# A change to a kernel

A Trainium2 kernel in raw Bass. Each change is traced through the code before it is run; then its result is given, and at the end why.

## The inputs

From the reference program:

~~~python
D_MODEL = 1024
BATCH = 1
SEQ = 256
DEPTH = 1
DEC_BATCH = 8
DEC_SEQ = 4
PAST_LEN = 256
PAGE_SIZE = 128
HEAD_DIM = 64
DSA_GROUPS = ((128, 1), (512, 4), (2048, 16))
DSA_HEADS = 4
DSA_BLOCK = 128
MOBA_HEADS = 4
MOBA_BLOCK = 256
MOBA_TOPK = 3
MOBA_Q_CHUNK = 64
ROT_DIM = HEAD_DIM // 4
ROPE_THETA = 500000.0
D_FF = -(-8 * D_MODEL // (3 * 256)) * 256
N_DSA_GROUPS = len(DSA_GROUPS)
DSA_WIDTH = N_DSA_GROUPS * DSA_HEADS * HEAD_DIM
DSA_OUT = DSA_HEADS * HEAD_DIM
MOBA_WIDTH = MOBA_HEADS * HEAD_DIM
W_IN_SPLITS = [DSA_WIDTH, 2 * DSA_WIDTH, 3 * DSA_WIDTH, 3 * DSA_WIDTH + MOBA_WIDTH,
               3 * DSA_WIDTH + 2 * MOBA_WIDTH, 3 * DSA_WIDTH + 3 * MOBA_WIDTH,
               3 * DSA_WIDTH + 3 * MOBA_WIDTH + D_MODEL]
W_IN_COLS = 3 * DSA_WIDTH + 3 * MOBA_WIDTH + 2 * D_MODEL
LN_EPS = 1e-5
ALPHA = (2 * DEPTH) ** 0.25
BETA = (8 * DEPTH) ** -0.25
kernel_name = "dilated_moba_gated_deepnorm_decoder_step"
_drawn_inputs = setup_inputs
def setup_inputs(seed: int = 0) -> dict:
    key = jax.random.key(seed)
    ks = jax.random.split(key, 24)
    f32 = jnp.float32
    nrm = lambda k, shape, s: jax.random.normal(k, shape, f32) * s
    n_pages = PAST_LEN // PAGE_SIZE
    n_used = DEC_BATCH * n_pages
    n_phys = n_used + max(1, n_used // 4)
    page_table = jax.random.permutation(ks[0], n_phys)[:n_used].reshape(DEC_BATCH, n_pages).astype(jnp.int32)
    lw = [min(w, PAST_LEN) for w, _ in DSA_GROUPS]
    return {
        'x_prompt': nrm(ks[1], (BATCH, SEQ, D_MODEL), 1.0),
        'x_sample': nrm(ks[2], (DEC_BATCH, DEC_SEQ, D_MODEL), 1.0),
        'cache_kv_a0': nrm(ks[3], (DEPTH, DEC_BATCH, lw[0], 2, DSA_HEADS, HEAD_DIM), 1.0),
        'cache_kv_a1': nrm(ks[4], (DEPTH, DEC_BATCH, lw[1], 2, DSA_HEADS, HEAD_DIM), 1.0),
        'cache_kv_a2': nrm(ks[5], (DEPTH, DEC_BATCH, lw[2], 2, DSA_HEADS, HEAD_DIM), 1.0),
        'cache_kv_b': nrm(ks[6], (DEPTH, n_phys, PAGE_SIZE, 2, MOBA_HEADS, HEAD_DIM), 1.0),
        'page_table': page_table,
        'c_prompt': nrm(ks[7], (BATCH, D_MODEL), 1.0),
        'c_sample': nrm(ks[8], (DEC_BATCH, D_MODEL), 1.0),
        'w_ada': nrm(ks[9], (DEPTH, D_MODEL, 6 * D_MODEL), 0.5 * D_MODEL ** -0.5),
        'b_ada': nrm(ks[10], (DEPTH, 6 * D_MODEL), 0.02),
        'w_in': nrm(ks[11], (DEPTH, D_MODEL, W_IN_COLS), D_MODEL ** -0.5),
        'w_pa': nrm(ks[12], (DEPTH, DSA_OUT, D_MODEL), DSA_OUT ** -0.5),
        'w_pb': nrm(ks[13], (DEPTH, MOBA_WIDTH, D_MODEL), MOBA_WIDTH ** -0.5),
        'w_o': nrm(ks[14], (DEPTH, D_MODEL, D_MODEL), BETA * D_MODEL ** -0.5),
        'ln1_g': 1.0 + nrm(ks[15], (DEPTH, D_MODEL), 0.02),
        'ln1_b': nrm(ks[16], (DEPTH, D_MODEL), 0.02),
        'w_up': nrm(ks[17], (DEPTH, D_MODEL, 2 * D_FF), D_MODEL ** -0.5),
        'w_down': nrm(ks[18], (DEPTH, D_FF, D_MODEL), BETA * D_FF ** -0.5),
        'ln2_g': 1.0 + nrm(ks[19], (DEPTH, D_MODEL), 0.02),
        'ln2_b': nrm(ks[20], (DEPTH, D_MODEL), 0.02),
    }
def setup_inputs(seed=0):
    import zlib
    import numpy as np
    out = dict(_drawn_inputs(seed))
    spreads = {}
    factors = {'cache_kv_b': 6.395, 'ln1_g': 7.707, 'ln1_b': 7.771, 'ln2_g': 8.014, 'ln2_b': 8.339}
    for name, (base, spread) in spreads.items():
        noise = np.random.default_rng([zlib.crc32(name.encode()), seed]).standard_normal(out[name].shape)
        drawn = base * np.exp(spread * noise) if base else spread * noise
        out[name] = __import__('jax').numpy.asarray(drawn.astype(out[name].dtype))
    for name, factor in factors.items():
        out[name] = (out[name] * factor).astype(out[name].dtype)
    return out
~~~

## The kernel

This version passes the check below. Parts that the changes do not touch are left out, as marked.

~~~python
import math
from contextlib import ExitStack
import concourse.bass as bass
from concourse import mybir
from concourse.alu_op_type import AluOpType as ALU
F32 = mybir.dt.float32
F32R = mybir.dt.float32r
ACT = mybir.ActivationFunctionType
D = 1024
KT = D // 128
PROMPT = 256
DEC_B, DEC_T = 8, 4
SAMPLE = DEC_B * DEC_T
TOK = PROMPT + SAMPLE
# ... lines 15 to 17 left out
E = 64
ROT = E // 4
THETA = 500000.0
D_FF = -(-8 * D // (3 * 256)) * 256
FT = D_FF // 128
# ... lines 23 to 27 left out
SCALE = E ** -0.5
NEG = -1.0e30
RAW = 3
SPLIT = 4
# ... lines 32 to 37 left out
ADA2 = WO0 + 4
UP0 = ADA2 + 2
DOWN0 = UP0 + 22
# ... lines 41 to 67 left out
    b, _, t = row_of(np.arange(128))
# ... lines 69 to 83 left out
C_MS = 256 + 2 * TOK
# ... lines 85 to 88 left out
C_EPS = C_MB0 + 128
C_SELM = C_EPS + 1
C_SEL = C_SELM + 8
C_END = C_SEL + SAMPLE
# ... lines 93 to 119 left out
class Count:
    def __init__(self, sem):
        self.sem, self.n = sem, 0
    def up(self, ins):
        ins.then_inc(self.sem, 1)
        self.n = self.n + 1
# ... lines 126 to 136 left out
    return sum(len(heads) for _, _, heads in UNITS[:u])
def keys_of(u):
    br, t, _ = UNITS[u]
# ... lines 140 to 142 left out
def build(nc, x_prompt, x_sample, cache_a, cache_rows, cache_b, page_table, c_prompt, c_sample, w_ada, b_ada, w_in,
# ... lines 144 to 148 left out
    def sb(name, shape, dt=F32, offset=None):
        size = 4
        for n in shape[1:]:
            size *= n
        if offset is None:
            offset = at[0]
            at[0] += (size + 31) // 32 * 32
        return nc.alloc_sbuf_tensor_at(name, list(shape), dt, offset=offset), offset
    xT, _ = sb("xT", [128, KT, TOK])
    act_hi, _ = sb("act_hi", [128, KT, TOK], F32R)
    act_lo, _ = sb("act_lo", [128, KT, TOK], F32R)
    raw, _ = sb("raw", [128, RAW, 2048])
    w_hi, _ = sb("w_hi", [128, SPLIT, 1024], F32R)
    w_lo, _ = sb("w_lo", [128, SPLIT, 1024], F32R)
    cst, _ = sb("cst", [128, C_END])
    qkvg, o_qkvg = sb("qkvg", [128, 32, TOK])
    kvin, _ = sb("kvin", [128, 2, 6, 256])
# ... lines 166 to 169 left out
    o_tokens, _ = sb("o_tokens", [128, 2, 2, 256])
    mod, _ = sb("mod", [128, 48, 9])
    rowbuf, _ = sb("rowbuf", [18, 3, 256])
    mod_t, _ = sb("mod_t", [128, 8, 9])
    c_hl, _ = sb("c_hl", [128, KT, 18], F32R)
    small, _ = sb("small", [128, 128])
    rows, _ = sb("rows", [64, 128])
    pages, _ = sb("pages", [1, DEC_B * N_PAGES], mybir.dt.int32)
    x_tok, _ = sb("x_tok", [128, 3, D], F32, o_tok)
    s_msk, _ = sb("s_msk", [128, 832], F32, o_tmp)
    s_prb, _ = sb("s_prb", [128, 832], F32, o_tmp + 832 * 4)
    s_prbT, _ = sb("s_prbT", [128, 10, 128], F32, o_qz)
    msk, _ = sb("msk", [128, 768], F32, o_tmp)
    prb, _ = sb("prb", [128, 2, 768], F32, o_tmp + 768 * 4)
    prbT, _ = sb("prbT", [128, 2, 768], F32, o_tmp + 3 * 768 * 4)
    oT_hi, _ = sb("oT_hi", [128, 4, TOK], F32R, o_kT)
    oT_lo, _ = sb("oT_lo", [128, 4, TOK], F32R, o_qz)
    assert 4 * TOK <= 2 * 832 and 4 * TOK <= 4 * 2 * 4 * 48
    f_hi, _ = sb("f_hi", [128, FT, TOK], F32R, o_qkvg)
    f_lo, _ = sb("f_lo", [128, FT, TOK], F32R, o_qkvg + FT * TOK * 4)
    assert o_qkvg + 2 * FT * TOK * 4 <= o_tok
    ln_rows, _ = sb("ln_rows", [128, 2, D], F32, o_tok)
    y_tok, _ = sb("y_tok", [128, 3, D], F32, o_tok + 2 * D * 4)
    silu_t, _ = sb("silu_t", [128, 2, TOK], F32, o_tmp)
    f_t, _ = sb("f_t", [128, 2, TOK], F32, o_tmp + 2 * TOK * 4)
    rstd, _ = sb("rstd", [128, TOK], F32, o_tmp + 4 * TOK * 4)
    h_t, _ = sb("h_t", [128, 2, TOK], F32, o_tmp + 5 * TOK * 4)
    k_more, _ = sb("k_more", [128, 2, 6, 256], F32, o_tmp)
    v_more, _ = sb("v_more", [128, 6, 256], F32, o_kT)
    o_masked, _ = sb("o_masked", [128, 2, 512], F32, o_qkvg + 8 * TOK * 4)
    gated, _ = sb("gated", [128, 4, TOK], F32, o_tmp)
    shift, _ = sb("shift", [128, TOK], F32, o_tmp)
    off_mean, _ = sb("off_mean", [128, TOK], F32, o_tmp + TOK * 4)
    off_sq, _ = sb("off_sq", [128, TOK], F32, o_tmp + 2 * TOK * 4)
    h2_t, _ = sb("h2_t", [128, KT, TOK], F32, o_qkvg + 16 * TOK * 4)
    rope_t, _ = sb("rope_t", [128, 2, TOK], F32, o_tmp)
# ... lines 206 to 212 stand in the diff
    psum = nc.alloc_psum_tensor("psum", [128, 8, 512], F32)
    def sem(name):
        return nc.alloc_semaphore(name)
    const_in, x_in, c_in, rows_in, pages_in = sem("const_in"), sem("x_in"), sem("c_in"), sem("rows_in"), sem("pages_in")
    ln_rows_in = sem("ln_rows_in")
    raw_in = [sem(f"raw_in{i}") for i in range(RAW)]
    kv_in = [sem(f"kv_in{i}") for i in range(KV_PLACES)]
    tables_in, moved, masked_s, sel_done, ln1_ready = (sem(n) for n in ("tables_in", "moved", "masked_s", "sel_done", "ln1_ready"))
    stored, y_stored = sem("stored"), sem("y_stored")
    hi_ready, lo_ready, half_used = sem("hi_ready"), sem("lo_ready"), sem("half_used")
    acc_free = [sem("acc_free0"), sem("acc_free1")]
    turned_c, turned_rows, turned_x = sem("turned_c"), sem("turned_rows"), sem("turned_x")
    c_silu, c_hi, c_ready = sem("c_silu"), sem("c_hi"), sem("c_ready")
    x_ready_act, x_ready_dve = sem("x_ready_act"), sem("x_ready_dve")
    rows_ready = sem("rows_ready")
    ada_done, ada_row, ada_turned, ada_mod = sem("ada_done"), sem("ada_row"), sem("ada_turned"), sem("ada_mod")
    h_ready, h_hi, h_lo = sem("h_ready"), sem("h_hi"), sem("h_lo")
    evicted, sin_done, cos_done, roped = sem("evicted"), sem("sin_done"), sem("cos_done"), sem("roped")
    x_scaled = sem("x_scaled")
    qz_zero, qz_ready = sem("qz_zero"), sem("qz_ready")
    tok_turned, v_tok, k_tok = sem("tok_turned"), sem("v_tok"), sem("k_tok")
    kt_turned, kt_x, kt_y, scored_s = sem("kt_turned"), sem("kt_x"), sem("kt_y"), sem("scored_s")
    max_s, exp_s, prob_s = sem("max_s"), sem("exp_s"), sem("prob_s")
    probT_turned, probT_s, pv_s = sem("probT_turned"), sem("probT_s"), sem("pv_s")
    scored, maxed, exped, turned, prbT_a, prbT_b, pv_done, o_ready = (sem(n) for n in (
        "scored", "maxed", "exped", "turned", "prbT_a", "prbT_b", "pv_done", "o_ready"))
    oT_turned, oT_h, oT_l = sem("oT_turned"), sem("oT_h"), sem("oT_l")
    gate_ready = sem("gate_ready")
    pab_done, gated_ready, merged, merged_hi, merged_lo = (sem(n) for n in (
        "pab_done", "gated_ready", "merged", "merged_hi", "merged_lo"))
    z_ready, shift_done, shift_ready, shifted, squared = (sem(n) for n in (
# ... lines 244 to 253 stand in the diff
    def halves_of(n):
        if isinstance(n, int) and n >= DOWN0:
            c = n - DOWN0
            return 2 * DOWN0 + 11 * (c // 6) + 2 * (c % 6)
        return 2 * n
    def raw_need(n, slot):
# ... lines 260 to 283 left out
        place, _ = kv_place(b, kind)
# ... lines 285 to 289 left out
    def split_hi(act, nb, slot4, rslot, hh, need, by_rows=False):
        act.wait_ge(raw_in[rslot], need)
        if not isinstance(nb, int) or nb >= SPLIT:
            act.wait_ge(half_used, nb - SPLIT + 1)
        nc.scalar.activation(part(w_hi, slot4, by_rows), raw_half(rslot, hh, by_rows), ACT.Copy).then_inc(hi_ready, 1)
    def split_lo(dve, nb, slot4, rslot, hh, by_rows=False):
        dve.wait_ge(hi_ready, nb + 1)
        nc.vector.tensor_tensor(part(w_lo, slot4, by_rows), raw_half(rslot, hh, by_rows),
                                part(w_hi, slot4, by_rows).bitcast(F32), ALU.subtract).then_inc(lo_ready, 1)
    def halves(first, last):
        out = []
        for n in range(first, last):
            by_rows = PAB0 <= n < WO0 or n >= DOWN0
            for hh in range(1 if n >= DOWN0 and (n - DOWN0) % 6 == 5 else 2):
                nb = halves_of(n) + hh
                out.append((nb, nb % SPLIT, n % RAW, hh, by_rows, raw_need(n, n % RAW)))
        return out
    ALL = {h[0]: h for h in halves(0, DOWN0 + 12)}
    LAST = max(ALL)
    def hi_static(act, nb):
        if nb in ALL:
            _, s, r, hh, by, need = ALL[nb]
            split_hi(act, nb, s, r, hh, need, by)
    def lo_static(dve, nb):
        if nb in ALL:
# ... lines 315 to 320 stand in the diff
    def _(sp):
        sp.dma_start(cst[:, 0:C_COS], const[:, 0:C_COS]).then_inc(const_in, 16)
        sp.dma_start(ctok[0:1, :], c_prompt).then_inc(c_in, 16)
        sp.dma_start(ctok[1:9, :], c_sample).then_inc(c_in, 16)
        sp.dma_start(rows[0:48, :], b_ada.rearrange("a (j p) -> (a j) p", p=128)).then_inc(rows_in, 16)
        sp.dma_start(rows[48:56, :], ln1_g.rearrange("a (j p) -> (a j) p", p=128)).then_inc(rows_in, 16)
        sp.dma_start(rows[56:64, :], ln1_b.rearrange("a (j p) -> (a j) p", p=128)).then_inc(rows_in, 16)
        sp.dma_start(pages[:], page_table.rearrange("b n -> (b n)").unsqueeze(0)).then_inc(pages_in, 16)
        def load(n, slot, src, dst, first_use):
            if not first_use:
                sp.wait_ge(lo_ready, halves_of(n - RAW + 1))
            sp.dma_start(dst, src).then_inc(raw_in[slot], 16)
        for n in range(MIX0):
            load(n, n % RAW, w_ada_v[:, :, 256 * n:256 * n + 256], raw8(n % RAW), n < RAW)
            if n == 3:
                sp.dma_start(x_tok[:, 0:2, :], x_prompt.rearrange("a (t p) d -> p (a t) d", p=128)).then_inc(x_in, 16)
                sp.dma_start(x_tok[0:SAMPLE, 2, :], x_sample.rearrange("b t d -> (b t) d")).then_inc(x_in, 16)
        sp.dma_start(cst[:, C_COS:C_END], const[:, C_COS:C_END]).then_inc(tables_in, 16)
        with sp.Fori(0, MIX_TRIPS) as i:
            for k in range(6):
                col = sp.snap((i * 3 + (k // 2 if k % 2 == 0 else N_ADA0 + k // 2)) * 256)
                sp.wait_ge(lo_ready, i * 12 + 2 * (MIX0 + k - RAW + 1))
                sp.sem_inc(sp_past, 1)
                src = (w_in_v if k % 2 == 0 else w_ada_v)[:, :, bass.ds(col, 256)]
                sp.dma_start(raw8((MIX0 + k) % RAW), src).then_inc(raw_in[(MIX0 + k) % RAW], 16)
        def load_kv(b, kind):
            dst, s = kv_tile(b, kind), kv_in[kv_place(b, kind)[0]]
            sp.dma_start(dst[:, 0, :], cache_a[0][b, :, kind, :]).then_inc(s, 16)
            sp.dma_start(dst[:, 1:3, :], cache_a[1][b, :, kind, :].rearrange("(n p) c -> p n c", p=128)).then_inc(s, 16)
            src = cache_a[2][b, :, kind, :].rearrange("(g r) c -> g r c", r=16)[:, 0:4, :]
# ... lines 351 to 382 left out
        for b in range(2):
            sp.wait_ge(kt_turned, 2 * (4 + b) + 2)
            load_kv(b, 1)
        load_static(GATE0 + 5)
        sp.wait_ge(scored_s, 2 * DEC_B)
        load_kv(2, 1)
        load_static(GATE0 + 6)
        for b in range(3, DEC_B):
            sp.wait_ge(pv_s, b - 2)
# ... lines 392 to 395 left out
        with sp.Fori(0, UP_TRIPS) as i:
            for k in range(6):
                n = UP0 + k
                col = sp.snap((i * 3 + k // 2) * 256 + (D_FF if k % 2 == 0 else 0))
                sp.wait_ge(lo_ready, i * 12 + 2 * (n - RAW + 1))
                sp.sem_inc(sp_past, 1)
                sp.dma_start(raw8(n % RAW), w_up_v[:, :, bass.ds(col, 256)]).then_inc(raw_in[n % RAW], 16)
        for n in range(UP0 + 6 * UP_TRIPS, DOWN0):
# ... lines 404 to 406 left out
        for n in range(DOWN0, DOWN0 + 12):
            c, hcol = (n - DOWN0) % 6, (n - DOWN0) // 6
            nk = min(4, FT - 4 * c)
            dst = raw[:, n % RAW, 0:512 * nk].rearrange("p (k n) -> p k n", k=nk)
            load(n, n % RAW, w_down_v[:, 4 * c:4 * c + nk, 512 * hcol:512 * hcol + 512], dst, False)
# ... lines 412 to 417 stand in the diff
        sp.wait_ge(stored, 16 * N_POOL_STORES)
        sp.wait_ge(moved, 16 * 3 * DEC_B)
    def mm3(out, hi_l, lo_l, hi_r, lo_r, start, stop):
        nc.tensor.matmul(out, hi_l, hi_r, start=start, stop=False, skip_group_check=True)
        nc.tensor.matmul(out, hi_l, lo_r, start=False, stop=False, skip_group_check=True)
        return nc.tensor.matmul(out, lo_l, hi_r, start=False, stop=stop, skip_group_check=True)
    def unit_mm(pe, nb, slot, bank, rhs_ready=None, before=0):
        pe.wait_ge(lo_ready, nb + 1)
        wh, wl = part(w_hi, slot, False), part(w_lo, slot, False)
        for k in range(KT):
            if rhs_ready is not None:
                pe.wait_ge(rhs_ready, before + k + 1)
            mm = mm3(psum[:, bank, 0:TOK], wh[:, k, :], wl[:, k, :], act_hi[:, k, :], act_lo[:, k, :], k == 0, k == KT - 1)
        mm.then_inc(half_used, 1)
    def ada_mm(pe, nb, slot, bank, hh):
        pe.wait_ge(lo_ready, nb + 1)
        wh, wl = part(w_hi, slot, False), part(w_lo, slot, False)
        out = psum[0:18, bank, 128 * hh:128 * hh + 128]
        for k in range(KT):
            nc.tensor.matmul(out, c_hl[:, k, :], wh[:, k, :], start=(k == 0), stop=False, skip_group_check=True)
            mm = nc.tensor.matmul(out, c_hl[:, k, :], wl[:, k, :], start=False, stop=(k == KT - 1), skip_group_check=True)
        mm.then_inc(half_used, 1)
# ... lines 440 to 449 left out
    def _(pe):
# ... lines 451 to 576 left out
        def prompt_scores(u):
# ... lines 578 to 581 left out
            for i, h in enumerate(heads):
                p0, c0 = E * (h % 2), 512 * i
# ... lines 584 to 650 left out
        def ada_static(a, chunk, bank):
            for hh in range(2):
                nb = 2 * chunk + hh
                ada_mm(pe, nb, nb % SPLIT, bank, hh)
# ... lines 655 to 659 left out
        for h in range(4):
            nb = 2 * PAB0 + h
            pe.wait_ge(lo_ready, nb + 1)
# ... lines 663 to 666 left out
            wh, wl = w_hi[:, nb % SPLIT, :], w_lo[:, nb % SPLIT, :]
            for m in range(4):
# ... lines 669 to 673 left out
                for k in range(2):
                    c = 512 * k + 128 * m
                    mm = mm3(psum[:, PAB_BANK[m], 0:TOK], wh[:, c:c + 128], wl[:, c:c + 128],
                             oT_hi[:, 2 * (h % 2) + k, :], oT_lo[:, 2 * (h % 2) + k, :], k == 0, k == 1)
                mm.then_inc(half_used if m == 3 else pab_done, 1)
            if h == 0:
# ... lines 680 to 686 stand in the diff
            ones_mm(3, xT, m, n == 0, n == KT - 1)
            mm = ones_mm(6, qkvg[:, 8:16, :], m, n == 0, n == KT - 1)
            if n == KT - 1:
                mm.then_inc(sums_done, 1)
# ... lines 691 to 708 stand in the diff
        ada_turn(pe, 23, 5, 23 % 3)
        def up_pair(j, first=False):
            for q in range(4):
                nb = j * 4 + (2 * UP0 + q)
                if q < 2 and first:
                    pe.wait_ge(z_ready, KT)
                elif q < 2:
# ... lines 716 to 721 left out
        up_pair(0, True)
        up_pair(1)
        up_pair(2)
        with pe.Fori(1, UP_TRIPS) as i:
            for k in range(UP_PAIRS):
                up_pair(i * 3 + k)
# ... lines 728 to 764 stand in the diff
        nc.scalar.activation(c_t[:], psum[:, 0, 0:72].rearrange("p (k c) -> p k c", c=9), ACT.Silu).then_inc(c_silu, 1)
        act.wait_ge(c_silu, 1)
        nc.scalar.activation(c_hl[:, :, 0:9], c_t[:], ACT.Copy).then_inc(c_hi, 1)
        for nb in range(AHEAD):
            hi_static(act, nb)
        def ada_rows(a, bank, slot, used):
            act.wait_ge(half_used, used)
            nc.scalar.activation(rowbuf[:, slot, :], psum[0:18, bank, 0:256], ACT.Copy).then_inc(ada_row, 1)
        for a in range(N_ADA0):
            hi_static(act, 2 * a + AHEAD)
            ada_rows(a, 5 + a % 3, a % 3, 2 * a + 2)
            hi_static(act, 2 * a + 1 + AHEAD)
            if a == 5:
                for j in range(2):
                    act.wait_ge(turned_x, j + 1)
                    nc.scalar.activation(xT[:, 4 * j:4 * j + 4, 0:128], psum[:, 1 + j, :].rearrange("p (k c) -> p k c", c=128),
                                         ACT.Copy).then_inc(x_ready_act, 1)
        for k in range(KT):
            act.wait_ge(h_ready, k + 1)
            nc.scalar.activation(act_hi[:, k, :], qkvg[:, k, :], ACT.Copy).then_inc(h_hi, 1)
        def mix(i, kinds):
            for k in range(6):
                nb0 = i * 12 + 2 * (MIX0 + k)
                for hh in range(2):
                    nb = nb0 + hh
                    if k % 2 == 0 and kinds[k // 2]:
                        act.wait_ge(half_used, nb + 1)
# ... lines 792 to 796 left out
                    kk = k + 2
# ... lines 798 to 817 left out
        for br, (c0, c1) in enumerate(((0, 544), (544, 832))):
# ... lines 819 to 821 left out
        def softmax_exp(u):
# ... lines 823 to 826 left out
            for i in range(len(UNITS[u][2])):
                r, n = rows_before(u) + i, keys_of(u)
                act.wait_ge(maxed, r + 1)
                nc.scalar.activation(prb[:, u % 2, i * n:i * n + n], msk[:, i * n:i * n + n], ACT.Exp,
                                     bias=small[:, 16 + r:17 + r], scale=SCALE, accum_out=small[:, 32 + r:33 + r]).then_inc(exped, 1)
# ... lines 832 to 839 left out
        for s in range(16):
# ... lines 841 to 847 left out
            if s == 2:
                for n0, n1, rows_n, turned_n in ((0, 3, 128, 1), (3, 4, 64, 1), (4, 6, 128, 2), (6, 8, SAMPLE, 2), (8, 10, SAMPLE, 3)):
                    act.wait_ge(probT_turned, turned_n)
                    c0 = 128 * (n0 % 4)
                    src = psum[0:rows_n, 4 + n0 // 4, c0:c0 + 128 * (n1 - n0)].rearrange("p (k c) -> p k c", c=128)
                    ins = nc.scalar.activation(s_prbT[0:rows_n, n0:n1, :], src, ACT.Copy)
# ... lines 854 to 863 left out
        def oT_leading(br):
            act.wait_ge(oT_turned, br + 1)
            nc.scalar.activation(oT_hi[:, 2 * br:2 * br + 2, 0:PROMPT], psum[:, 3 - br, :].rearrange("p (k c) -> p k c", c=PROMPT),
                                 ACT.Copy).then_inc(oT_h, 1)
        oT_leading(0)
        act.wait_ge(sel_done, 1)
        nc.scalar.activation(oT_hi[:, :, PROMPT:TOK], psum[:, 7, 0:4 * SAMPLE].rearrange("p (k c) -> p k c", c=SAMPLE),
                             ACT.Copy).then_inc(oT_h, 1)
# ... lines 872 to 875 left out
        hi_static(act, 2 * ADA1 + AHEAD)
        sigmoids(12, 16)
        hi_static(act, 2 * ADA1 + 1 + AHEAD)
        sigmoids(16, 18)
        sigmoids(22, 24)
        hi_static(act, 2 * ADA1 + 2 + AHEAD)
        hi_static(act, 2 * ADA1 + 3 + AHEAD)
        ada_rows(21, 4, 21 % 3, 2 * ADA1 + 4)
        for h in range(4):
            hi_static(act, 2 * PAB0 + h + AHEAD)
            if h % 2 == 1:
                for m in range(2 * h - 2, 2 * h + 2):
                    act.wait_ge(merged, m + 1)
                    nc.scalar.activation(act_hi[:, m, :], qkvg[:, m, :], ACT.Copy).then_inc(merged_hi, 1)
        def square(m, ready, value):
            act.wait_ge(ready, value)
# ... lines 892 to 922 stand in the diff
        hi_static(act, 2 * ADA2 + 3 + AHEAD)
        def up_pair(j, k, i):
            for q in range(4):
                nb = j * 4 + (2 * UP0 + q)
                if q < 2:
                    act.wait_ge(half_used, nb + 1)
# ... lines 929 to 931 left out
                if isinstance(j, int):
                    hi_static(act, nb + AHEAD)
                else:
                    n2 = UP0 + 2 * k + 2 + q // 2
                    split_hi(act, nb + AHEAD, q, n2 % RAW, q % 2, (i * 2 + raw_need(n2, n2 % RAW) // 16) * 16)
                if q >= 2:
                    fi = j * 2 + (q - 2)
                    act.wait_ge(f_ready, fi + 1)
                    nc.scalar.activation(block_at(f_hi, fi), f_t[:, q - 2, :], ACT.Copy).then_inc(f_hi_ready, 1)
        for j in range(3):
            up_pair(j, j, 0)
            if j == 1:
                act.wait_ge(x1_scaled, 1)
                for m in range(KT):
                    nc.scalar.activation(xT[:, m, :], xT[:, m, :], ACT.Identity, bias=lnp[:, 72 + m:73 + m],
                                         scale=lnp[:, 64 + m:65 + m]).then_inc(x1_ready, 1)
        with act.Fori(1, UP_TRIPS) as i:
            for k in range(UP_PAIRS):
                up_pair(i * 3 + k, k, i)
        for j in range(UP_PAIRS * UP_TRIPS, PAIRS):
            up_pair(j, 0, 0)
        for nb in range(2 * DOWN0, LAST + 1):
# ... lines 954 to 969 stand in the diff
        def link(ins):
            dve_link.up(ins)
            dve.wait_ge(dve_link.sem, dve_link.n)
        dve.wait_ge(c_hi, 1)
        V.tensor_tensor(c_hl[:, :, 9:18], c_t[:], c_hl[:, :, 0:9].bitcast(F32), ALU.subtract).then_inc(c_ready, 1)
        dve.wait_ge(turned_rows, 1)
        V.tensor_copy(lnp[:, 0:64], psum[:, 1, 0:64]).then_inc(rows_ready, 1)
        for nb in range(AHEAD):
            lo_static(dve, nb)
        dve.wait_ge(rows_ready, 1)
        V.tensor_scalar(lnp[:, 64:80], lnp[:, 48:64], ALPHA, None, ALU.mult).then_inc(ln1_ready, 1)
        def ada_add(a, bank):
            dve.wait_ge(ada_turned, a + 1)
            dst = mod[:, 2 * a:2 * a + 2, :] if isinstance(a, int) else mod[:, bass.ds(a * 2, 2), :]
            src = psum[:, bank, 256:292].rearrange("p (k h c) -> p k c h", k=2, h=2)
            V.tensor_reduce(dst, src, mybir.AxisListType.X, ALU.add).then_inc(ada_mod, 1)
        def add_bias(b0, b1, a_done):
            dve.wait_ge(ada_mod, a_done)
            link(V.tensor_tensor(mod[:, b0:b1, :], mod[:, b0:b1, :],
# ... lines 989 to 1061 left out
        gain, bias = (lnp[:, c:c + 8].unsqueeze(2).broadcast_to([128, 8, 9]) for c in (48, 56))
# ... lines 1063 to 1067 left out
        for g in range(4):
            for hp in range(2):
                for h2 in range(2):
                    dst = qz[E * h2:E * h2 + E, g, hp, :, :].rearrange("p q (s c) -> p q s c", c=16)
                    dst = dst[:, :, 0:3:2, 8 * hp + 4 * h2:8 * hp + 4 * h2 + 4]
                    src = qkvg[E * h2:E * h2 + E, q_blk(g, hp), PROMPT:TOK].rearrange("p (s q t) -> p q s t", s=2, t=4)
# ... lines 1074 to 1089 left out
        for j, (c0, c1, bank, o0) in enumerate(((0, 448, 2, 0), (448, 544, 3, 0), (544, 832, 3, 96))):
            ins = V.tensor_tensor_reduce(s_msk[:, c0:c1], psum[:, bank, o0:o0 + c1 - c0], cst[:, C_MS + c0:C_MS + c1],
# ... lines 1092 to 1096 left out
        def softmax_max(u):
# ... lines 1098 to 1104 left out
            for i in range(len(heads)):
                r = rows_before(u) + i
                src = psum[:, 2:4, :].rearrange("p b c -> p (b c)")[:, 512 * i:512 * i + n]
# ... lines 1108 to 1117 left out
        def out_copy(u):
# ... lines 1119 to 1123 left out
            for i, h in enumerate(heads):
                ins = V.tensor_scalar(o_tokens[:, t, br, E * h:E * h + E], psum[:, 6, E * i:E * i + E],
                                      small[:, 96 + r0 + i:97 + r0 + i], None, ALU.mult)
            ins.then_inc(o_ready, 1)
        def own_rows(half):
# ... lines 1129 to 1132 left out
            for br in range(2):
                ins = V.tensor_tensor(o_masked[:, half, 256 * br:256 * br + 256].rearrange("p (j e) -> p j e", e=E),
# ... lines 1135 to 1163 left out
        for nb in range(2 * ADA1, 2 * ADA1 + 4):
            lo_static(dve, nb + AHEAD)
        def merged_rest(m):
            dve.wait_ge(merged_hi, m + 1)
            V.tensor_tensor(act_lo[:, m, :], qkvg[:, m, :], act_hi[:, m, :].bitcast(F32), ALU.subtract).then_inc(merged_lo, 1)
        for h in range(4):
            dve.wait_ge(gate_ready, (1, 3, 3, 5)[h])
            for m in range(4):
# ... lines 1172 to 1174 left out
                else:
                    dve.wait_ge(half_used, 2 * PAB0 + h + 1)
# ... lines 1177 to 1180 left out
                V.tensor_tensor(dst, psum[:, PAB_BANK[m], 0:TOK], gate, ALU.mult).then_inc(gated_ready, 1)
            lo_static(dve, 2 * PAB0 + h + AHEAD)
            if h == 1:
                ada_add(21, 4)
# ... lines 1185 to 1187 left out
        def residual(m, bank, gi, done):
            g3 = mod[:, 8 * gi + m, 1:9].unsqueeze(2).broadcast_to([128, DEC_B, DEC_T])
            t3 = h_t[:, m % 2, 0:SAMPLE].rearrange("p (b t) -> p b t", t=DEC_T)
            p3 = psum[:, bank, PROMPT:TOK].rearrange("p (b t) -> p b t", t=DEC_T)
            link(V.tensor_tensor(t3, p3, g3, ALU.mult))
            link(V.tensor_tensor(xT[:, m, PROMPT:TOK], xT[:, m, PROMPT:TOK], h_t[:, m % 2, 0:SAMPLE], ALU.add))
            V.scalar_tensor_tensor(xT[:, m, 0:PROMPT], psum[:, bank, 0:PROMPT], mod[:, 8 * gi + m, 0:1], xT[:, m, 0:PROMPT],
                                   ALU.mult, ALU.add).then_inc(done, 1)
# ... lines 1196 to 1235 stand in the diff
        add_bias(40, 48, 24)
        def up_pair(j, k):
            for q in range(4):
                nb = j * 4 + (2 * UP0 + q)
                fi = j * 2 + (q - 2)
                if q >= 2:
                    dve.wait_ge(half_used, nb + 1)
                    dve.wait_ge(silu_ready, fi + 1)
                    if not isinstance(j, int) or j >= 1:
                        dve.wait_ge(f_lo_ready, fi - 1)
                    V.tensor_tensor(f_t[:, q - 2, :], psum[:, q % 2, 0:TOK], silu_t[:, q - 2, :], ALU.mult).then_inc(f_ready, 1)
                if isinstance(j, int):
                    lo_static(dve, nb + AHEAD)
                else:
                    split_lo(dve, nb + AHEAD, q, (UP0 + 2 * k + 2 + q // 2) % RAW, q % 2)
                if q >= 2:
                    dve.wait_ge(f_hi_ready, fi + 1)
                    V.tensor_tensor(block_at(f_lo, fi), f_t[:, q - 2, :], block_at(f_hi, fi).bitcast(F32), ALU.subtract).then_inc(f_lo_ready, 1)
# ... lines 1254 to 1260 left out
        dve.wait_ge(x1_ready, KT)
        def second(hcol):
            for m in range(4):
                if m < 3:
                    dve.wait_ge(down_done, 3 * hcol + m + 1)
                else:
                    dve.wait_ge(half_used, 2 * DOWN0 + 11 * hcol + 11)
                residual(4 * hcol + m, 4 * hcol + m, 5, z2_ready)
        for nb in range(2 * DOWN0, 2 * DOWN0 + 11):
            lo_static(dve, nb + AHEAD)
# ... lines 1271 to 1295 stand in the diff
        def cos_mult(blk, ru):
            pool.wait_ge(evicted, ru + 1)
            nc.gpsimd.tensor_tensor(block_at(qkvg, blk), block_at(qkvg, blk), cst[:, C_COS:C_COS + TOK], ALU.mult).then_inc(cos_done, 1)
        pool.wait_ge(tables_in, 16)
        with pool.Fori(0, 12) as i:
            cos_mult(i, i)
        for blk in range(18, 22):
            cos_mult(blk, blk - 6)
        nc.gpsimd.tensor_scalar(xT[:], xT[:], ALPHA, None, ALU.mult).then_inc(x_scaled, 1)
        pool.wait_ge(k_tok, 8)
        pool.wait_ge(v_tok, 8)
        for kind in range(2):
            for g in range(4):
                lo = PROMPT - (min(WIN[g], PROMPT) if g < 3 else PROMPT)
# ... lines 1310 to 1312 left out
        for kind in range(2):
            for g in range(4):
                dst = kv_sample[g][:, (BUF[g] - DEC_T if g < 3 else 0):, 256 * kind:256 * kind + 256]
                src = tok[0:SAMPLE, 2, kind, 256 * g:256 * g + 256]
                pool.dma_start(dst, src).then_inc(stored, 16)
        for m in range(KT):
# ... lines 1319 to 1326 stand in the diff
            pool_step_count.up(ins)
            pool.wait_ge(pool_step, pool_step_count.n)
        pool_step_count = Count(pool_step)
        xs, hs = xT[:, :, PROMPT:TOK], h2_t[:, :, PROMPT:TOK]
        xs4, hs4 = (v.rearrange("p k (b t) -> p k b t", t=DEC_T) for v in (xs, hs))
# ... lines 1332 to 1342 stand in the diff
        pool.dma_start(ln_rows[:, 0, :], ln2_g.broadcast_to([128, D])).then_inc(ln_rows_in, 16)
        pool.dma_start(ln_rows[:, 1, :], ln2_b.broadcast_to([128, D])).then_inc(ln_rows_in, 16)
        with pool.Fori(0, DEC_B) as b:
            pool.wait_ge(half_used, b * 5 + 2 * UP0)
# ... lines 1347 to 1352 stand in the diff
_OUTS = [(1, PROMPT, D), (DEC_B, DEC_T, D)] + \
        [(1, 1, min(w, PROMPT), 2, 4, E) for w in WIN] + [(1, 1, PROMPT, 2, 4, E)] + \
        [(1, DEC_B, b, 2, 4, E) for b in BUF] + [(1, DEC_B, DEC_T, 2, 4, E)]
def kernel(**inputs):
    import numpy as np
    import concourse.bacc as bacc
# ... lines 1359 to 1380 left out
~~~

## The check

Each version is built for the chip and then run in the instruction-level simulator with its race detector on. The run must end, and the outputs must be finite and agree with the reference within bounds. A version can fail by a data race, a semaphore race, a deadlock, NaN or inf, wrong values, a read of memory that it has not written, or a refusal by the build. The simulator fills memory that was never written with NaN and refuses most reads of bytes that still belong to an earlier tile.

## Change 1, to the kernel above

~~~diff
--- before.py
+++ after.py
@@ -206,7 +206,7 @@
     ctok, _ = sb("ctok", [9, D], F32, o_tmp)
     c_t, _ = sb("c_t", [128, KT, 9], F32, o_tmp + 8 * TOK * 4)
     lnp, _ = sb("lnp", [128, 80])
-    st6, _ = sb("st6", [128, 3, 2, 6])
+    st6, _ = sb("st6", [128, 3, 4, 6])
     ident = cst[:, C_ID:C_ID + 128]
     ones = cst[:, C_ONE:C_ONE + 128]
     assert at[0] <= nc.sbuf_usable_end
@@ -244,10 +244,12 @@
         "z_ready", "shift_done", "shift_ready", "shifted", "squared"))
     sums_done, off_ready, var_ready, std_ready, rstd_ready = (sem(n) for n in (
         "sums_done", "off_ready", "var_ready", "std_ready", "rstd_ready"))
+    centred = sem("centred")
     centred_s, h2s_ready, pool_step, x1_scaled = (sem(n) for n in ("centred_s", "h2s_ready", "pool_step", "x1_scaled"))
     x1_ready, h2_ready, h2_hi, h2_lo = (sem(n) for n in ("x1_ready", "h2_ready", "h2_hi", "h2_lo"))
     silu_ready, f_ready, f_hi_ready, f_lo_ready = sem("silu_ready"), sem("f_ready"), sem("f_hi_ready"), sem("f_lo_ready")
     down_done, z2_ready, z2_turned = sem("down_done"), sem("z2_ready"), sem("z2_turned")
+    z2_kept, y_gained, y_done_pool = sem("z2_kept"), sem("y_gained"), sem("y_done_pool")
     var2, std2, rs2, y_norm, y_done = sem("var2"), sem("std2"), sem("rs2"), sem("y_norm"), sem("y_done")
     dve_link = Count(sem("dve_link"))
     sp_past, pe_past, dve_past = sem("sp_past"), sem("pe_past"), sem("dve_past")
@@ -315,6 +317,10 @@
             _, s, r, hh, by, need = ALL[nb]
             split_lo(dve, nb, s, r, hh, by)
     PAB_BANK = (0, 1, 6, 3)
+    SHIFT_BLOCKS = 2
+    SHIFT_ORDER = (4, 5, 6, 7, 0, 1, 2, 3)
+    SUM_ORDER = (4, 0, 1, 2, 3, 5, 6, 7)
+    SUMS_AFTER = {5: (0, 1), 6: (2, 3, 4), 7: (5,)}
     AHEAD = SPLIT
     block = ctx.enter_context(nc.Block())
     @block.sync
@@ -412,6 +418,8 @@
         for t in range(3):
             rows_n = 128 if t < 2 else SAMPLE
             sp.wait_ge(y_done, t + 1)
+            if t < 2:
+                sp.wait_ge(y_done_pool, t + 1)
             dst = y_prompt[0, 128 * t:128 * t + 128, :] if t < 2 else y_sample.rearrange("b t d -> (b t) d")
             sp.dma_start(dst, y_tok[0:rows_n, t, :]).then_inc(y_stored, 16)
         sp.wait_ge(y_stored, 16 * 3)
@@ -680,7 +688,6 @@
                 ada_turn(pe, 21, 4, 21 % 3)
         def ones_mm(bank, src, m, first, last):
             return nc.tensor.matmul(psum[:, bank, 0:TOK], ones, src[:, m, :], start=first, stop=last)
-        SUM_ORDER = (5, 6, 0, 1, 2, 3, 4, 7)
         def sums(n):
             m = SUM_ORDER[n]
             pe.wait_ge(squared, n + 1)
@@ -691,18 +698,17 @@
         for m in range(KT):
             pe.wait_ge(*((gated_ready, 13 + m) if m < 2 else (z_ready, m - 1)))
             unit_mm(pe, 2 * WO0 + m, (2 * WO0 + m) % SPLIT, m % 2, merged_lo if m == 0 else None)
-            if 1 <= m <= 4:
-                pe.wait_ge(z_ready, m)
-                mm = ones_mm(2, xT, m - 1, m == 1, m == 4)
-                if m == 4:
-                    mm.then_inc(shift_done, 1)
-            if m == 7:
-                sums(0)
-        for n in range(1, 6):
-            sums(n)
-        ada_static(22, ADA2, 7)
-        for n in range(6, KT):
-            sums(n)
+            if m == SHIFT_BLOCKS:
+                for k in range(SHIFT_BLOCKS):
+                    pe.wait_ge(z_ready, k + 1)
+                    mm = ones_mm(2, xT, k, k == 0, k == SHIFT_BLOCKS - 1)
+                mm.then_inc(shift_done, 1)
+            for n in SUMS_AFTER.get(m, ()):
+                sums(n)
+        sums(6)
+        ada_mm(pe, 2 * ADA2, (2 * ADA2) % SPLIT, 7, 0)
+        sums(7)
+        ada_mm(pe, 2 * ADA2 + 1, (2 * ADA2 + 1) % SPLIT, 7, 1)
         pe.wait_ge(ada_mod, 22)
         ada_static(23, ADA2 + 1, 5)
         ada_turn(pe, 22, 7, 22 % 3)
@@ -728,37 +734,45 @@
         for j in range(UP_PAIRS * UP_TRIPS, PAIRS):
             up_pair(j)
         def z2_turn(m):
-            pe.wait_ge(z2_ready, 4 * (m // 4 + 1))
+            if m == 4:
+                pe.wait_ge(z2_kept, 3)
+            pe.wait_ge(z2_ready, max(m + 1, 4))
             for t in range(3):
                 nt = 128 if t < 2 else SAMPLE
-                mm = nc.tensor.transpose(psum[0:nt, t + 3 * (m // 4), 128 * (m % 4):128 * (m % 4) + 128],
-                                         xT[:, m, 128 * t:128 * t + nt], ident)
-            mm.then_inc(z2_turned, 1)
+                nc.tensor.transpose(psum[0:nt, t, 128 * (m % 4):128 * (m % 4) + 128],
+                                    xT[:, m, 128 * t:128 * t + nt], ident).then_inc(z2_turned, 1)
+        def down_mm(hcol, kk, m):
+            nb = 2 * DOWN0 + 11 * hcol + kk // 2
+            wh, wl = w_hi[:, nb % SPLIT, :], w_lo[:, nb % SPLIT, :]
+            for k in range(2):
+                c = 512 * k + 128 * m
+                mm = mm3(psum[:, 4 * hcol + m, 0:TOK], wh[:, c:c + 128], wl[:, c:c + 128],
+                         f_hi[:, kk + k, :], f_lo[:, kk + k, :], kk + k == 0, kk + k == FT - 1)
+            if m == 3:
+                mm.then_inc(half_used, 1)
+            elif kk == FT - 2:
+                mm.then_inc(down_done, 1)
         for hcol in range(2):
-            for kk in range(0, FT, 2):
-                nb = 2 * DOWN0 + 11 * hcol + kk // 2
-                pe.wait_ge(lo_ready, nb + 1)
-                wh, wl = w_hi[:, nb % SPLIT, :], w_lo[:, nb % SPLIT, :]
+            for kk in range(0, FT if hcol == 0 else FT - 6, 2):
+                pe.wait_ge(lo_ready, 2 * DOWN0 + 11 * hcol + kk // 2 + 1)
                 if hcol == 0:
-                    pe.wait_ge(f_lo_ready, kk // 2 + 1)
+                    pe.wait_ge(f_lo_ready, kk + 2)
                 if hcol == 0 and kk == 0:
                     pe.wait_ge(f_ready, 2 * PAIRS)
                 if hcol == 1 and kk == 0:
                     pe.wait_ge(ada_mod, 24)
                 for m in range(4):
-                    for k in range(2):
-                        c = 512 * k + 128 * m
-                        mm = mm3(psum[:, 4 * hcol + m, 0:TOK], wh[:, c:c + 128], wl[:, c:c + 128],
-                                 f_hi[:, kk + k, :], f_lo[:, kk + k, :], kk + k == 0, kk + k == FT - 1)
-                    if m == 3:
-                        mm.then_inc(half_used, 1)
-                    elif kk == FT - 2:
-                        mm.then_inc(down_done, 1)
+                    down_mm(hcol, kk, m)
                 if hcol == 1 and kk == 4:
                     for m in range(4):
                         z2_turn(m)
-        for m in range(4, 8):
-            z2_turn(m)
+        pe.wait_ge(lo_ready, 2 * DOWN0 + 22)
+        for m in range(4):
+            for kk in range(FT - 6, FT, 2):
+                down_mm(1, kk, m)
+            if m >= 1:
+                z2_turn(4 + m - 1)
+        z2_turn(7)
     @block.scalar
     def _(act):
         act.wait_ge(turned_c, 1)
@@ -892,31 +906,34 @@
             nc.scalar.activation(qkvg[:, 8 + m, :], xT[:, m, :], ACT.Square).then_inc(squared, 1)
         for m in range(KT):
             hi_static(act, 2 * WO0 + m + AHEAD)
+            if m == SHIFT_BLOCKS:
+                act.wait_ge(shift_done, 1)
+                nc.scalar.activation(shift[:], psum[:, 2, 0:TOK], ACT.Copy, scale=float(KT // SHIFT_BLOCKS)).then_inc(shift_ready, 1)
             if m == 4:
-                act.wait_ge(shift_done, 1)
-                nc.scalar.activation(shift[:], psum[:, 2, 0:TOK], ACT.Copy, scale=2.0).then_inc(shift_ready, 1)
-            if m == 6:
+                square(4, z_ready, 5)
+                square(0, shifted, 5)
+            if m == 5:
+                square(1, shifted, 6)
+                square(2, shifted, 7)
+                square(3, shifted, 8)
                 square(5, z_ready, 6)
-            if m == 7:
-                square(6, z_ready, 7)
-        for m in range(5):
-            square(m, shifted, 4 + m)
-        square(7, z_ready, 8)
-        ada_rows(22, 7, 22 % 3, 2 * ADA2 + 2)
+            if m >= 6:
+                square(m, z_ready, m + 1)
+        hi_static(act, 2 * ADA2 + AHEAD)
         nc.scalar.activation(small[:, 70:71], cst[:, C_EPS:C_EPS + 1], ACT.Sqrt)
         act.wait_ge(sums_done, 1)
         nc.scalar.activation(off_mean[:], psum[:, 3, 0:TOK], ACT.Copy).then_inc(off_ready, 1)
         nc.scalar.activation(off_sq[:], psum[:, 3, 0:TOK], ACT.Square).then_inc(off_ready, 1)
         act.wait_ge(var_ready, 1)
         nc.scalar.activation(rstd[:], off_sq[:], ACT.Sqrt, bias=cst[:, C_EPS:C_EPS + 1]).then_inc(std_ready, 1)
-        hi_static(act, 2 * ADA2 + AHEAD)
         hi_static(act, 2 * ADA2 + 1 + AHEAD)
+        ada_rows(22, 7, 22 % 3, 2 * ADA2 + 2)
         ada_rows(23, 5, 23 % 3, 2 * ADA2 + 4)
         for m in range(KT):
             act.wait_ge(h2_ready, m + 1)
             nc.scalar.activation(act_hi[:, m, 0:PROMPT], h2_t[:, m, 0:PROMPT], ACT.Identity,
                                  bias=mod[:, 24 + m, 0:1]).then_inc(h2_hi, 1)
-            if m == 1:
+            if m == 2:
                 act.wait_ge(h2s_ready, 1)
                 nc.scalar.activation(act_hi[:, :, PROMPT:TOK], h2_t[:, :, PROMPT:TOK], ACT.Copy).then_inc(h2_hi, 1)
         hi_static(act, 2 * ADA2 + 2 + AHEAD)
@@ -954,16 +971,18 @@
             hi_static(act, nb + AHEAD)
         for t in range(3):
             nt = 128 if t < 2 else SAMPLE
+            act.wait_ge(z2_turned, 10 + t)
+            nc.scalar.activation(y_tok[0:nt, t, 0:512], psum[0:nt, t, :], ACT.Copy).then_inc(z2_kept, 1)
+        nc.scalar.activation(small[:, 70:71], cst[:, C_EPS:C_EPS + 1], ACT.Sqrt)
+        for t in range(3):
+            nt = 128 if t < 2 else SAMPLE
             act.wait_ge(var2, t + 1)
             nc.scalar.activation(small[0:nt, 60 + t:61 + t], small[0:nt, 51 + 2 * t:52 + 2 * t], ACT.Sqrt,
                                  bias=cst[0:nt, C_EPS:C_EPS + 1]).then_inc(std2, 1)
-        act.wait_ge(ln_rows_in, 32)
-        for t in range(3):
-            nt = 128 if t < 2 else SAMPLE
-            act.wait_ge(rs2, t + 1)
-            for hcol in range(2):
-                nc.scalar.activation(y_tok[0:nt, t, 512 * hcol:512 * hcol + 512], psum[0:nt, t + 3 * hcol, :], ACT.Identity,
-                                     bias=small[0:nt, 66 + t:67 + t], scale=small[0:nt, 63 + t:64 + t]).then_inc(y_norm, 1)
+            if t < 2:
+                act.wait_ge(rs2, t + 1)
+                nc.scalar.activation(y_tok[:, t, 0:512], y_tok[:, t, 0:512], ACT.Identity,
+                                     bias=small[:, 66 + t:67 + t], scale=small[:, 63 + t:64 + t]).then_inc(y_norm, 1)
     @block.vector
     def _(dve):
         V = nc.vector
@@ -1196,40 +1215,40 @@
         dve.wait_ge(x_scaled, 1)
         for m in range(KT):
             dve.wait_ge(half_used, 2 * WO0 + m + 1)
-            if m >= 5:
-                dve.wait_ge(shifted, m - 4)
+            if m >= 4:
+                dve.wait_ge(shifted, m - 3)
             residual(m, m % 2, 2, z_ready)
             lo_static(dve, 2 * WO0 + m + AHEAD)
-        ada_add(22, 7)
+        lo_static(dve, 2 * ADA2 + AHEAD)
         dve.wait_ge(off_ready, 2)
         V.tensor_tensor(off_sq[:], psum[:, 6, 0:TOK], off_sq[:], ALU.subtract).then_inc(var_ready, 1)
-        for j in range(2):
-            x4 = xT[:, 4 * j:4 * j + 4, 0:PROMPT]
-            ins = V.tensor_tensor(x4, x4, off_mean[:, 0:PROMPT].unsqueeze(1).broadcast_to([128, 4, PROMPT]), ALU.subtract)
-            if j == 0:
-                link(ins)
-        dve_link.up(ins)
+        x4 = xT[:, 0:4, 0:PROMPT]
+        dve_link.up(V.tensor_tensor(x4, x4, off_mean[:, 0:PROMPT].unsqueeze(1).broadcast_to([128, 4, PROMPT]), ALU.subtract))
         dve.wait_ge(std_ready, 1)
         V.reciprocal(rstd[:], rstd[:]).then_inc(rstd_ready, 1)
         dve.wait_ge(rstd_ready, 1)
         dve.wait_ge(dve_link.sem, dve_link.n)
         def h2_rest(m):
-            dve.wait_ge(h2_hi, m + 1 if m < 2 else m + 2)
+            dve.wait_ge(h2_hi, m + 1 if m < 3 else m + 2)
             V.scalar_tensor_tensor(act_lo[:, m, 0:PROMPT], h2_t[:, m, 0:PROMPT], mod[:, 24 + m, 0:1], act_hi[:, m, 0:PROMPT].bitcast(F32),
                                    ALU.add, ALU.subtract).then_inc(h2_lo, 1)
         for m in range(KT + 1):
+            if m in (4, 6):
+                dve.wait_ge(centred, m // 2 - 1)
             if m < KT:
                 V.scalar_tensor_tensor(h2_t[:, m, 0:PROMPT], xT[:, m, 0:PROMPT], mod[:, 32 + m, 0:1], rstd[:, 0:PROMPT],
                                        ALU.mult, ALU.mult).then_inc(h2_ready, 1)
-            if m == 2:
-                dve.wait_ge(h2_hi, 3)
+            if m == 3:
+                dve.wait_ge(h2_hi, 4)
                 V.tensor_tensor(act_lo[:, :, PROMPT:TOK], h2_t[:, :, PROMPT:TOK], act_hi[:, :, PROMPT:TOK].bitcast(F32),
                                 ALU.subtract).then_inc(h2_lo, 1)
                 h2_rest(0)
-            if m >= 2:
+                h2_rest(1)
+            if m >= 3:
                 h2_rest(m - 1)
-            if m == 3 or m == 5:
-                lo_static(dve, 2 * ADA2 + AHEAD + (m - 3) // 2)
+            if m == 4:
+                lo_static(dve, 2 * ADA2 + 1 + AHEAD)
+        ada_add(22, 7)
         ada_add(23, 5)
         lo_static(dve, 2 * ADA2 + 2 + AHEAD)
         lo_static(dve, 2 * ADA2 + 3 + AHEAD)
@@ -1271,25 +1290,47 @@
         second(0)
         for nb in range(2 * DOWN0 + 11, LAST + 1):
             lo_static(dve, nb + AHEAD)
+        def piece(t, q):
+            nt = 128 if t < 2 else SAMPLE
+            src = y_tok[0:nt, t, 256 * q:256 * q + 256] if q < 2 else psum[0:nt, t, 256 * (q - 2):256 * (q - 2) + 256]
+            dve_link.up(V.bn_stats(st6[0:nt, t, q, :], src))
+        for t in range(3):
+            dve.wait_ge(z2_kept, t + 1)
+            piece(t, 0)
+            piece(t, 1)
         second(1)
-        dve.wait_ge(z2_turned, 8)
         for t in range(3):
             nt = 128 if t < 2 else SAMPLE
-            for hcol in range(2):
-                link(V.bn_stats(st6[0:nt, t, hcol, :], psum[0:nt, t + 3 * hcol, :]))
+            dve.wait_ge(z2_turned, 3 * 7 + t + 1)
+            piece(t, 2)
+            piece(t, 3)
+            dve.wait_ge(dve_link.sem, dve_link.n)
             V.bn_aggr(small[0:nt, 50 + 2 * t:52 + 2 * t], st6[0:nt, t, :, :].rearrange("p a b -> p (a b)")).then_inc(var2, 1)
+        dve.wait_ge(ln_rows_in, 32)
+        dve.wait_ge(var2, 3)
+        def gained(t, c0, c1, src):
+            nt = 128 if t < 2 else SAMPLE
+            dve_link.up(V.scalar_tensor_tensor(y_tok[0:nt, t, c0:c1], src, small[0:nt, 50 + 2 * t:51 + 2 * t],
+                                               ln_rows[0:nt, 0, c0:c1], ALU.subtract, ALU.mult))
+        def biased(t, c0, c1):
+            nt = 128 if t < 2 else SAMPLE
+            dve.wait_ge(dve_link.sem, dve_link.n)
+            V.scalar_tensor_tensor(y_tok[0:nt, t, c0:c1], y_tok[0:nt, t, c0:c1], small[0:nt, 63 + t:64 + t],
+                                   ln_rows[0:nt, 1, c0:c1], ALU.mult, ALU.add).then_inc(y_done, 1)
         for t in range(3):
             nt = 128 if t < 2 else SAMPLE
             dve.wait_ge(std2, t + 1)
             link(V.reciprocal(small[0:nt, 63 + t:64 + t], small[0:nt, 60 + t:61 + t]))
             V.scalar_tensor_tensor(small[0:nt, 66 + t:67 + t], small[0:nt, 50 + 2 * t:51 + 2 * t], -1.0, small[0:nt, 63 + t:64 + t],
                                    ALU.mult, ALU.mult).then_inc(rs2, 1)
-        dve.wait_ge(ln_rows_in, 32)
         for t in range(3):
             nt = 128 if t < 2 else SAMPLE
-            dve.wait_ge(y_norm, 2 * t + 2)
-            link(V.tensor_tensor(y_tok[0:nt, t, :], y_tok[0:nt, t, :], ln_rows[0:nt, 0, :], ALU.mult))
-            V.tensor_tensor(y_tok[0:nt, t, :], y_tok[0:nt, t, :], ln_rows[0:nt, 1, :], ALU.add).then_inc(y_done, 1)
+            gained(t, 512, D, psum[0:nt, t, :])
+            if t == 2:
+                gained(t, 0, 512, y_tok[0:nt, t, 0:512])
+                biased(t, 0, D)
+            else:
+                biased(t, 512, D)
     @block.gpsimd
     def _(pool):
         nc.gpsimd.memset(qz[:], 0.0).then_inc(qz_zero, 1)
@@ -1319,8 +1360,8 @@
             pool.wait_ge(gated_ready, 8 * (m // 4) + 4 + m % 4 + 1)
             nc.gpsimd.tensor_tensor(qkvg[:, m, :], qkvg[:, m, :], gated[:, m % 4, :], ALU.add).then_inc(merged, 1)
         pool.wait_ge(shift_ready, 1)
-        for m in (5, 6, 7, 0, 1, 2, 3, 4):
-            if m < 5:
+        for m in SHIFT_ORDER:
+            if m < 4:
                 pool.wait_ge(z_ready, m + 1)
             nc.gpsimd.tensor_tensor(xT[:, m, :], xT[:, m, :], shift[:], ALU.subtract).then_inc(shifted, 1)
         def step(ins):
@@ -1332,11 +1373,19 @@
         by_token = lambda v: v[:, PROMPT:TOK].unsqueeze(1).broadcast_to([128, KT, SAMPLE])
         by_batch = lambda i: mod[:, 8 * i:8 * i + 8, 1:9].unsqueeze(3).broadcast_to([128, KT, DEC_B, DEC_T])
         pool.wait_ge(off_ready, 1)
-        step(nc.gpsimd.tensor_tensor(xs, xs, by_token(off_mean), ALU.subtract))
+        nc.gpsimd.tensor_tensor(xs, xs, by_token(off_mean), ALU.subtract).then_inc(centred_s, 1)
+        def centre(m):
+            x2 = xT[:, m:m + 2, 0:PROMPT]
+            nc.gpsimd.tensor_tensor(x2, x2, off_mean[:, 0:PROMPT].unsqueeze(1).broadcast_to([128, 2, PROMPT]),
+                                    ALU.subtract).then_inc(centred, 1)
+        centre(4)
+        pool.wait_ge(centred_s, 1)
         pool.wait_ge(rstd_ready, 1)
         step(nc.gpsimd.tensor_tensor(hs, xs, by_token(rstd), ALU.mult))
         step(nc.gpsimd.tensor_tensor(hs4, hs4, by_batch(4), ALU.mult))
         nc.gpsimd.tensor_tensor(hs4, hs4, by_batch(3), ALU.add).then_inc(h2s_ready, 1)
+        centre(6)
+        pool.wait_ge(centred, 2)
         pool.wait_ge(h2_ready, KT)
         nc.gpsimd.tensor_tensor(xT[:], xT[:], rstd[:].unsqueeze(1).broadcast_to([128, KT, TOK]), ALU.mult).then_inc(x1_scaled, 1)
         pool.wait_ge(stored, 16 * N_POOL_STORES)
@@ -1347,6 +1396,13 @@
             for g in range(3):
                 pool.dma_start(kv_sample[g][bass.ds(b, 1), 0:BUF[g] - DEC_T, :],
                                cache_rows[g][bass.ds(b, 1), DEC_T:BUF[g], :]).then_inc(moved, 16)
+        pool.wait_ge(ln_rows_in, 32)
+        for t in range(2):
+            y = y_tok[:, t, 0:512]
+            pool.wait_ge(y_norm, t + 1)
+            nc.gpsimd.tensor_tensor(y, y, ln_rows[:, 0, 0:512], ALU.mult).then_inc(y_gained, 1)
+            pool.wait_ge(y_gained, t + 1)
+            nc.gpsimd.tensor_tensor(y, y, ln_rows[:, 1, 0:512], ALU.add).then_inc(y_done_pool, 1)
     ctx.close()
 _INS = ["x_prompt", "x_sample", "cache_kv_a0", "cache_kv_a1", "cache_kv_a2", "cache_kv_b", "page_table", "c_prompt", "c_sample",
         "w_ada", "b_ada", "w_in", "w_pa", "w_pb", "w_o", "ln1_g", "ln1_b", "w_up", "w_down", "ln2_g", "ln2_b"]
~~~

### Trace

1. Hunks, in order.
- `st6` grows from [128,3,2,6] to [128,3,4,6].
- New semaphores are `centred`, `z2_kept`, `y_gained`, `y_done_pool`.
- New constants are `SHIFT_BLOCKS`, `SHIFT_ORDER`, `SUMS_AFTER`; `SUM_ORDER` moves there with a new order.
- SP waits on `y_done_pool` for t<2.
- PE: the shift sum uses two blocks (bank 2), the sums into banks 3/6 interleave earlier, and ada chunk 22 (bank 7) is split around `sums(7)`.
- PE tail: `z2_turn` reuses banks 0..2 and increments `z2_turned` per transpose; `down_mm` reorders the last three steps of banks 4..7.
- ACT: shift scale, square order, place of `ada_rows(22)`, sample part at m==2, early copies to `y_tok[..,0:512]`, `act.wait_ge(ln_rows_in, 32)` removed.
- DVE: `shifted` waits, centring of blocks 0..3 only, h2 order, four-piece statistics, `gained`/`biased`.
- Pool: shift order, `centre(4)`, `centre(6)`, final gain and bias for t<2.

2. Shift. PE at m=2 runs unit 2, waits `z_ready` 1 and 2, sums blocks 0,1 into bank 2 and raises `shift_done`. ACT at m=2 first does hi_static(2*WO0+6), which needs `half_used` 2*WO0+3; unit 2 gives it before the shift waits. Scale is 8/2=4, up from 2.0 for four blocks, which is consistent. Pool shifts 4,5,6,7 at once, then 0..3 after `z_ready` m+1. DVE waits `shifted` m-3: m=4 needs 1 (block 4), m=7 needs 4 (block 7). No circle forms.

3. Does `shift` land on live `gated`? Both start at o_tmp. Pool's merge reads feed `merged`, `merged_hi`, `merged_lo`, and unit 0 waits on those. Closed by `merged_lo if m == 0`.

4. Squares. ACT issues 4,0 at m=4; 1,2,3,5 at m=5; 6; 7. The order 4,0,1,2,3,5,6,7 equals `SUM_ORDER`. The waits `shifted` 5,6,7,8 name blocks 0,1,2,3. PE sums(0),(1) follow unit 5 and need `squared` 2. ACT's m=5 hi_static needs `half_used` 2*WO0+6, given by unit 5 ahead of those sums. sums(2..4) need `squared` 5, sums(5) needs 6, sums(6) needs 7, which ACT's m=6 supplies. All are reachable.

5. Ada chunk 22. After sums(6), ada_mm(2*ADA2) raises `half_used` to 2*ADA2+1, freeing ACT's hi_static(2*ADA2+4) and DVE's matching lo_static. sums(7) then raises `sums_done`. The second half's low part (2*WO0+9) was written at DVE m=5. Its start flag clears bank 7's bits, not the finished data of columns 0:128. ACT runs `ada_rows(22)` before the h2 loop and DVE runs `ada_add(22, 7)` after it; nothing in the loop needs `ada_mod` 23. That ordering holds.

6. h2. ACT's `h2_hi` counts are blocks 0,1,2 = 1,2,3; sample = 4; block 3 = 5. DVE waits 4 at m==3, and h2_rest uses m+1 for m<3, else m+2. `h2_lo` is sample first, then blocks 0..7, as before. Pool's `centred` 1 covers blocks 4,5 and 2 covers 6,7; DVE waits 4//2-1=1 and 6//2-1=2. Samples are centred separately under `centred_s`. `off_mean` lies under `silu_t[:,1]`, but ACT's first silu needs PE products of all h2 blocks, hence `centred` 2. Could pool's `rstd` scaling meet uncentred blocks? `h2_ready` KT and `centred` 2 precede it.

7. Down projection. `f_lo_ready` kk+2 matches blocks kk, kk+1; the maximum is 22=FT. For hcol 1 the loop takes kk=0..14 (eight halves), then halves 19,20,21 relative to 2*DOWN0. Half 21's high part needs `half_used` +18, reached at kk=12, so three of the four slots hold 19..21 with no overwrite. `down_done` reaches 4,5,6 for m=0..2, and m=3 raises `half_used` to +22. z2_turn(4) after m=1 needs `z2_ready` 5, from residual 4 after `down_done` 4. There is no deadlock.

8. Banks 0..2 reuse. `z2_turned` is 9 after m=0..2, then 10,11,12, matching ACT's 10+t. PE rewrites only after `z2_kept` 3. DVE's pieces 2,3 wait 22+t, exactly the m=7 transposes. No two engines share a bank.

9. What did the early `y_tok` write lose? New ACT code: `act.wait_ge(z2_turned, 10 + t)`, then a copy into `y_tok[0:nt, t, 0:512]`. `y_tok` sits at o_tok + 2*D*4, floats 2048..5119 per partition. `tok` is indexed `tok[0:SAMPLE, 2, kind, 256 * g:...]`, so it has three token tiles of 2*1024 floats: tile 1 is floats 2048..4095, tile 2 kind 0 is 4096..5119. These are the same bytes, given that o_tok is `tok`'s offset; the allocation line itself is left out.

10. Who reads `tok`? Pool's stores do, among others: `pool.dma_start(dst, src).then_inc(stored, 16)`. Their completion is observed by `pool.wait_ge(stored, 16 * N_POOL_STORES)`, which follows the instruction that raises `x1_scaled`. Afterwards Pool issues `ln_rows` loads, raising `ln_rows_in`. The old ACT waited `ln_rows_in` 32 before any `y_tok` write, so the stores were ordered before it. That wait is deleted from ACT and appears only in DVE, after the copies, and in Pool's final part.

11. Is there another path? `z2_turned` comes from PE, which depends on `z2_ready`, `lo_ready` and `f_lo_ready`. Through DVE, `x1_ready` leads back to `x1_scaled`, raised before Pool's `stored` wait. Pool's later work before the copies is only DMAs counted by `moved` and `ln_rows_in`; the printed `moved` wait is SP's at the end, as is SP's `stored` wait. The Trainium skill says only a DMA's completion semaphore shows it has finished; issuing it on Pool proves nothing. The left-out lines of SP and DVE could hold a wait, but none printed does. So the store's read of `tok` and ACT's write of `y_tok` are unordered, though far apart in time.

12. Final part. `bn_aggr` takes 24 values from four 256-wide pieces, after `dve_link`. (x-mean)*gain, then *rstd+bias, matches the reference; rstd is waited through `link`. Pool's half uses `y_norm` t+1 and `y_gained`. SP waits on both halves. ACT's `rs2` wait for t=0 precedes `std2` 2 without a circle. The 144 extra bytes of `st6` cannot be totalled from the printed lines.

13. Weighing. Counts, slots, banks and arithmetic agree. The one fault is the early `y_tok` copy over `tok` without the removed `ln_rows_in` wait, met on every schedule by an ordering-based detector. Forecast: a data race. What remains doubtful is whether a left-out line supplies the order, or whether the detector only notices accesses close in time.

Verdict before the run: it fails with a data race (chance of passing: 37 in 100).

### Result

The version failed with a data race.

~~~text
RaceCondition: Single-core race (core 0)
WRITE(y_tok_82) without proper synchronization with prior op READ(tok_60) that updates stored to 16, but this WRITE only waited on stored >= 0. The prior op is SDMA packets on SWDGE queue 0 (qPoolDynamic) engines 0,1,2,3,4,5,6,7,8,9,10,11,12,13,14,15 (#0 on engine 0).
Prior Instruction I-7398 :  PL DMACopy wait:S[v_tok]>=8 out=[dt.float32@out_2_set:[[512, 128], [1, 256]]] in=[dt.float32@tok_60_set+2048:[[6144, 128], [1, 256]]] queue=qPoolDynamic mode=Copy oob_is_err=True cce_op=AluOpType.bypass single_packet=False ant_dge_precooked=False  update:S[stored]+=16
Current Instruction I-5987 : ACT Activation wait:S[z2_turned]>=10 out=[dt.float32@y_tok_82_set:[[3072, 128], [1, 512]]] in=[dt.float32@psum_set:[[4096, 128], [1, 512]], 0, 1, 0] func=ActivationFunctionType.Copy  update:S[z2_kept]++1
~~~

## Trying a fix

Steps 9 to 11 found it: the message's WRITE(y_tok_82), I-5987 on ACT with z2_turned>=10, overtakes the READ(tok_60) of Pool's store I-7398, which raises `stored`. ACT has to regain `ln_rows_in` 32, this time ahead of the early copies.

~~~diff
--- before.py
+++ after.py
@@ -970,4 +970,5 @@
         for nb in range(2 * DOWN0, LAST + 1):
             hi_static(act, nb + AHEAD)
+        act.wait_ge(ln_rows_in, 32)
         for t in range(3):
             nt = 128 if t < 2 else SAMPLE
~~~

Pool issues both `ln_rows` loads only after its wait for all stores, so `ln_rows_in` 32 orders every store's read before the copies, as it did for the old normalisation. Pool needs nothing from ACT's tail before issuing them, so no circle forms through `z2_kept`. The early copies and all later work on `y_tok` stay. The remaining risk is a second fault hidden in the reordered sums, centring or final pieces. Chance of passing: 85 in 100.

The patched version passed the check.

The pass confirms that `ln_rows_in` 32 ahead of the copies supplies the missing order and that no deadlock or second fault follows in the simulator; the patched version was not run on a chip. It cures the fault and keeps the early copies. It gives up their overlap with the two `ln_rows` loads, whose bytes they do not touch: "ACT has to regain `ln_rows_in` 32" is too strong, since ACT could wait for `16 * N_POOL_STORES` on `stored` itself (not run).

## Why change 1 failed

The deciding rule is that a compute engine may overwrite a DMA's source only when its write is ordered after the DMA's read. The Trainium skill's DMA page says that only the full completion count shows that a transfer is done. Before the change, ACT's `act.wait_ge(ln_rows_in, 32)` carried that knowledge, because Pool issues the loads behind its wait for all its stores. A chip has no such order in the failing version either, so a late store could send out `y_tok` values. The whole up projection probably separates the two, so whether it would ever strike is open (not run).

The trace in hindsight. The forecast was right. Step 10 decided it, and step 11 closed the detour through `x1_scaled`. Recounted: `y_tok` spans floats 2048 to 5119, the loop for hcol 1 runs kk=0..14, and `z2_turned` 10+t and 22+t match the transposes. Step 9 rested on the left-out allocation of `tok`; the message's row length and offset bear out its layout. The result settles both doubts of step 13: no left-out line supplies the order, and the detector does object to accesses far apart in time. The patched version's pass agrees with step 13 that this was the one fault the check could find.

To carry over. When a change moves an engine's first write to an aliased buffer ahead of a wait, or drops that wait, trace what the wait carried indirectly: here a wait for loaded rows also proved that earlier DMA reads of the same bytes had completed.
